# A change to a kernel

A Trainium2 kernel in Tile. Each change is traced through the code before it is run; then its result is given, and at the end why.

## The inputs

From the reference program:

~~~python
D_MODEL = 1024
BATCH = 1
SEQ = 256
DEPTH = 2
D_MIX = D_MODEL
D_RG = D_MIX // 2
RG_BLOCKS = 8
RG_BLOCK_W = D_RG // RG_BLOCKS
CONV_W = 4
RG_C = 8.0
GLA_HEADS = 4
GLA_VD = D_MIX - D_RG
GLA_KD = GLA_VD // 2
GLA_DK = GLA_KD // GLA_HEADS
GLA_DV = GLA_VD // GLA_HEADS
GLA_RANK = 16
GLA_TAU = 16.0
GLA_CHUNK = 64
D_IN = 2 * D_RG + 2 * GLA_KD + 2 * GLA_VD + GLA_RANK
D_FF = 2816
N_EXPERTS = 8
TOP_K = 2
N_DENSE = (DEPTH + 1) // 2
N_MOE = DEPTH // 2
EPS = 1e-6
kernel_name = "hybrid_rglru_gla_moe_adaln_trunk"
_drawn_inputs = setup_inputs
def setup_inputs(seed: int = 0) -> dict:
    key = jax.random.key(seed)
    ks = jax.random.split(key, 32)
    def nrm(k, shape, scale):
        return scale * jax.random.normal(k, shape, jnp.float32)
    a0 = jax.random.uniform(ks[13], (DEPTH, D_RG), jnp.float32, 0.9, 0.999)
    a_root = a0 ** (1.0 / RG_C)
    rg_lambda = jnp.log(a_root) - jnp.log1p(-a_root)
    return {
        "x": nrm(ks[0], (BATCH, SEQ, D_MODEL), 1.0),
        "c": nrm(ks[1], (BATCH, D_MODEL), 1.0),
        "ada_w": nrm(ks[2], (DEPTH, D_MODEL, 6 * D_MODEL), 0.5 * D_MODEL ** -0.5),
        "ada_b": nrm(ks[3], (DEPTH, 6 * D_MODEL), 0.01),
        "norm_mix_g": 1.0 + nrm(ks[4], (DEPTH, D_MODEL), 0.05),
        "norm_ffn_g": 1.0 + nrm(ks[5], (DEPTH, D_MODEL), 0.05),
        "w_in": nrm(ks[6], (DEPTH, D_MODEL, D_IN), D_MODEL ** -0.5),
        "rg_conv_w": nrm(ks[7], (DEPTH, CONV_W, D_RG), CONV_W ** -0.5),
        "rg_conv_b": nrm(ks[8], (DEPTH, D_RG), 0.01),
        "rg_wa": nrm(ks[9], (DEPTH, RG_BLOCKS, RG_BLOCK_W, RG_BLOCK_W), RG_BLOCK_W ** -0.5),
        "rg_ba": nrm(ks[10], (DEPTH, D_RG), 0.01),
        "rg_wx": nrm(ks[11], (DEPTH, RG_BLOCKS, RG_BLOCK_W, RG_BLOCK_W), RG_BLOCK_W ** -0.5),
        "rg_bx": nrm(ks[12], (DEPTH, D_RG), 0.01),
        "rg_lambda": rg_lambda,
        "gla_wg2": nrm(ks[14], (DEPTH, GLA_RANK, GLA_KD), GLA_RANK ** -0.5),
        "gla_bg": nrm(ks[15], (DEPTH, GLA_KD), 0.1),
        "gla_norm_g": 1.0 + nrm(ks[16], (DEPTH, GLA_DV), 0.05),
        "w_out": nrm(ks[17], (DEPTH, D_MIX, D_MODEL), D_MIX ** -0.5),
        "ffn_w1": nrm(ks[18], (N_DENSE, D_MODEL, D_FF), D_MODEL ** -0.5),
        "ffn_w3": nrm(ks[19], (N_DENSE, D_MODEL, D_FF), D_MODEL ** -0.5),
        "ffn_w2": nrm(ks[20], (N_DENSE, D_FF, D_MODEL), D_FF ** -0.5),
        "router_w": nrm(ks[21], (N_MOE, D_MODEL, N_EXPERTS), D_MODEL ** -0.5),
        "moe_w1": nrm(ks[22], (N_MOE, N_EXPERTS, D_MODEL, D_FF), D_MODEL ** -0.5),
        "moe_w3": nrm(ks[23], (N_MOE, N_EXPERTS, D_MODEL, D_FF), D_MODEL ** -0.5),
        "moe_w2": nrm(ks[24], (N_MOE, N_EXPERTS, D_FF, D_MODEL), D_FF ** -0.5),
        "final_g": 1.0 + nrm(ks[25], (D_MODEL,), 0.05),
    }
def setup_inputs(seed=0):
    import zlib
    import numpy as np
    out = dict(_drawn_inputs(seed))
    spreads = {}
    factors = {'rg_conv_b': 4.403, 'rg_ba': 64.0, 'rg_bx': 44.518, 'gla_bg': 3.915, 'gla_norm_g': 3.926}
    for name, (base, spread) in spreads.items():
        noise = np.random.default_rng([zlib.crc32(name.encode()), seed]).standard_normal(out[name].shape)
        drawn = base * np.exp(spread * noise) if base else spread * noise
        out[name] = __import__('jax').numpy.asarray(drawn.astype(out[name].dtype))
    for name, factor in factors.items():
        out[name] = (out[name] * factor).astype(out[name].dtype)
    return out
~~~

## The kernel

This version passes the check below. Parts that the changes do not touch are left out, as marked.

~~~python
from contextlib import ExitStack
import concourse.bass as bass
import concourse.tile as tile
from concourse import mybir
from concourse._compat import with_exitstack
from concourse.masks import make_identity
F32 = mybir.dt.float32
F32R = mybir.dt.float32r
BF16 = mybir.dt.bfloat16
I32 = mybir.dt.int32
AF = mybir.ActivationFunctionType
ALU = mybir.AluOpType
AX = mybir.AxisListType
PSUM = bass.MemoryType.PSUM
P = 128
H = 64
SEQ, D, DEPTH = 256, 1024, 2
NT = SEQ // P
KD = D // P
DFF = 2816
KF = DFF // P
NE = 8
EPS = 1e-6
TAU = 16.0
RAW_BUFS = 6
MORE = 4
AHEAD = 3
SPLIT_BUFS = 5
HOLD_N = {0: (1, 0, 0, 0, 3), "f": (0,), 1: (2, 0, 0, 0, 2)}
LATE_ADA = 0
X_AT = 0
AT_DENSE = 4
ON = ((False,), (False,), (True,), (True,), (True,), (True,), (False,), (False,), (False,), (True,))
FILLS = ((2, 1, 1, 1, 1, 1, 1, 1, 1, 2), (0, 0, 1, 3, 0, 0, 0, 0, 0, 0))
HOLD_E = (0, 1, 1, 1, 1)
WIDE = 3
Q = 32
TURNS = "000" + "110" * 18 + "10" * 6 + "111"
_COLS = {}
def _plan_cols():
    off = 0
    for name, n in (
        ("nmg", 16), ("nfg", 16), ("cT", 8), ("convw", 32), ("convb", 8), ("ba", 8),
        ("bx", 8), ("lam", 8), ("bg", 4), ("glag", 2), ("rw", 64), ("ab", 96),
    ):
        _COLS[name] = (off, n)
        off += n
    return off
NCOLS = _plan_cols()
# ... lines 50 to 71 left out
):
    nc = tc.nc
    pe, dve, act, pool = nc.tensor, nc.vector, nc.scalar, nc.gpsimd
    cst = ctx.enter_context(tc.tile_pool(name="cst", bufs=1))
    wk = ctx.enter_context(tc.tile_pool(name="wk", bufs=2))
    rawp = ctx.enter_context(tc.tile_pool(name="rawp", bufs=RAW_BUFS))
    splp = ctx.enter_context(tc.tile_pool(name="splp", bufs=SPLIT_BUFS))
    front = ctx.enter_context(ExitStack())
    pre = front.enter_context(tc.tile_pool(name="pre", bufs=1))
    psb = ctx.enter_context(tc.tile_pool(name="psb", bufs=2, space=PSUM))
    psm = ctx.enter_context(tc.tile_pool(name="psm", bufs=2, space=PSUM))
    banks = [front.enter_context(tc.tile_pool(name="psa", bufs=4, space=PSUM))]
    uid = [0]
    def nm(s):
        uid[0] += 1
        return f"{s}{uid[0]}"
    def pa():
        return banks[0].tile([P, 512], F32, tag="a", name=nm("pa"))
    def pb():
        return psb.tile([P, 512], F32, tag="b", name=nm("pb"))
    def pm():
        return psm.tile([P, 512], F32, tag="m", name=nm("pm"))
    def const(shape, dt, name, pl=cst):
        return pl.tile(shape, dt, tag=name, name=name)
    BANKS = (pm, pm, pa, pa)
    pools = [rawp]
    once = []
    last_load = []
    def slot():
        if once:
            pl = once.pop(0)
        else:
            pl = pools.pop(0)
            pools.append(pl)
        if callable(pl):
            return pl()
        return pl.tile([P, 2048], F32, tag="raw", name=nm("raw"))
    def load(ap):
        t = slot()
        last_load[:] = [nc.sync.dma_start(t[:], ap)]
        return t
    def split(src, n=1024):
        hi = splp.tile([P, 1024], F32R, tag="whi", name=nm("whi"))
        lo = splp.tile([P, 1024], F32R, tag="wlo", name=nm("wlo"))
        with ExitStack() as order:
            if holds:
                for i in holds.pop(0):
                    order.enter_context(tc.issue_after(i.ins))
            act.activation(hi[:, :n], src, AF.Copy)
            dve.tensor_tensor(lo[:, :n], src, hi[:, :n].bitcast(F32), op=ALU.subtract)
        return hi, lo
    holds = []
    def hold(*plan):
        holds[:] = [behind for n, *behind in plan for _ in range(n)]
    def mm3(ps, l_hi, l_lo, r_hi, r_lo, first, last):
        pe.matmul(ps, l_hi, r_hi, start=first, stop=False)
        pe.matmul(ps, l_hi, r_lo, start=False, stop=False)
        return pe.matmul(ps, l_lo, r_hi, start=False, stop=last)
# ... lines 130 to 132 left out
    def col(name, i, n=1):
        o = _COLS[name][0] + i
        return cv[:, o:o + n]
# ... lines 136 to 180 left out
    def transpose(o, i):
        return pe.transpose(o, i, ident[:i.shape[0], :i.shape[0]])
    gate_m = const([P, D], F32, "gate_m", pre)
    gate_f = const([P, D], F32, "gate_f")
# ... lines 185 to 188 left out
    def ada(layer, kind, on_dve=True, bank=pb):
        n = ("sh_m", "sc_m", "gt_m", "sh_f", "sc_f", "gt_f").index(kind)
        is_gate = kind[:2] == "gt"
        acc = pre.tile([P, D], F32, tag="acc", name=nm("acc"))
# ... lines 193 to 229 left out
        else:
# ... lines 231 to 237 left out
            row = wk.tile([P, 512], F32, tag="s", name=nm("row"))
# ... lines 239 to 243 left out
            m = cst.tile([P, KD], F32, tag=f"{kind}{layer}", name=f"{kind}{layer}")
# ... lines 245 to 255 left out
    def put(*slices):
        queue.extend([g, 4] for g in slices)
    def left():
        return sum(n for _, n in queue)
    def fill(n):
        while queue and queue[0][1] == 0:
            next(queue.pop(0)[0])
        for _ in range(n):
            todo = [q for q in queue if q[1] > 0]
            if not todo:
                break
            next(todo[0][0])
            todo[0][1] -= 1
    def rest():
        fill(left())
        fill(0)
    sums = {}
    def square(t, c):
        if c == 0:
            sums[t] = wk.tile([P, 2], F32, tag=f"ss{t}", name=nm("ss"))
        junk = wk.tile([P, 512], F32, tag="s", name=nm("junk"))
        act.activation(junk[:], xs[:, t, c * 512:(c + 1) * 512], AF.Square, accum_out=sums[t][:, c:c + 1])
    def rms(t):
        ss = sums[t]
        rs = wk.tile([P, 1], F32, tag=f"rs{t}", name=nm("rs"))
        dve.tensor_scalar(rs[:], ss[:, 0:1], ss[:, 1:2], D * EPS, op0=ALU.add, op1=ALU.add)
        pool.tensor_tensor(rs[:], rs[:], mhalf[:, 0:1], op=ALU.pow)
        return rs
    def norm(kind, layer, h_hi, h_lo, alone=False):
        turned = []
        def block(t, c):
# ... lines 287 to 290 left out
            dg = pre.tile([P, P], F32, tag=f"dg{t}", name=nm("dg"))
# ... lines 292 to 299 left out
        def modulate():
            a, b = mod["sc_" + kind, layer], mod["sh_" + kind, layer]
            marks = []
            for j in range(4):
                tv = turned[j][:].rearrange("p (k t) -> p k t", k=2)
                h = pre.tile([P, 2, SEQ], F32, tag="h32", name=nm("h32"), bufs=2)
# ... lines 306 to 316 left out
    def wide(tag):
        return pre.tile([P, KD, SEQ], F32R, tag=tag, name=nm(tag))
    def load_fill(ap, n):
        t = load(ap)
        fill(n)
        return t
    def stationary_pair(ps, unit, h_hi, h_lo):
        parts = [split(unit[:, 0:1024]), split(unit[:, 1024:2048])]
        pv = ps.rearrange("p (b t) -> p b t", b=2)
        for b in range(2):
            for k in range(KD):
                hi, lo = parts[k // 4]
                o = (k % 4) * 256 + b * P
                wh, wl = hi[:, o:o + P], lo[:, o:o + P]
                pe.matmul(pv[:, b, :], wh, h_hi[:, k, :], start=(k == 0), stop=False)
                pe.matmul(pv[:, b, :], wh, h_lo[:, k, :], start=False, stop=False)
                pe.matmul(pv[:, b, :], wl, h_hi[:, k, :], start=False, stop=(k == KD - 1))
        return pv
    def residual(units, l_hi, l_lo, gate, block, n_fill=0, keep=0):
        acc = [[pb(), pb()], [pa(), pa()]]
        n = 2 * len(units)
        def add(k0, parts, t, c):
            for i, (hi, lo) in enumerate(parts):
                k = k0 + i
                last = mm3(acc[t][c][:], l_hi[:, k, t * P:(t + 1) * P], l_lo[:, k, t * P:(t + 1) * P],
                           hi[:, c * 512:(c + 1) * 512], lo[:, c * 512:(c + 1) * 512], k == 0, k == n - 1)
            return last
        def parts_of(u):
            w = load(units[u])
            if left() > keep:
                fill(n_fill)
            return [split(w[:, i * 1024:(i + 1) * 1024]) for i in range(2)]
# ... lines 349 to 353 left out
        parts = parts_of(len(units) - 2) + parts_of(len(units) - 1)
        for t in range(NT):
            for c in range(2):
                last = add(n - 4, parts, t, c)
                s = slice(c * 512, (c + 1) * 512)
                y = pre.tile([P, 512], F32, tag="y", name=nm("y"), bufs=2)
# ... lines 360 to 363 left out
    def mixer(layer, fills, h_hi, h_lo, after_norm, next_block):
        with (tc.tile_pool(name=f"mix{layer}", bufs=1) as mp,
              tc.tile_pool(name=f"mid{layer}", bufs=1, side="right", reuse_waits="tile") as md):
            def mt(shape, name, dt=F32):
                return (mp if name in ("ee", "ur") else md).tile(shape, dt, tag=name, name=f"{name}{layer}")
# ... lines 369 to 402 left out
            def chunks(t):
                return t.rearrange("p b (c i) -> p (b c) i", i=64)
# ... lines 405 to 483 left out
            for h in range(2):
                dve.copy_predicated(st[:, h], cmask[:].unsqueeze(1).to_broadcast([P, 4, P]),
                                    sc[h][:].rearrange("p (n i) -> p n i", n=4))
            def natural(u0, dst, func):
                ps = [pa(), pa()]
                for i in range(2):
# ... lines 490 to 501 left out
            vg = cst.tile([P, NT, D], F32, tag="xn", name=nm("vg"))
# ... lines 503 to 572 left out
    def dense(layer, per_unit, h_hi, h_lo, next_block):
        fill(AT_DENSE)
        with tc.tile_pool(name="ffn", bufs=1) as fp:
            a_hi = fp.tile([P, KF, SEQ], F32R, tag="a_hi", name="a_hi")
            a_lo = fp.tile([P, KF, SEQ], F32R, tag="a_lo", name="a_lo")
            for u in range(11):
                p1, p3 = pa(), pa()
                stationary_pair(p1[:], load(f1[u]), h_hi, h_lo)
                s = wk.tile([P, 512], F32, tag="s", name=nm("s"))
# ... lines 582 to 592 left out
    def router_set():
        layer = DEPTH - 1
        A, B = mod["sc_f", layer], mod["sh_f", layer]
# ... lines 596 to 605 left out
    def router_block():
        rwa, lb = ready["rwa"], ready["lb"]
        l = const([P, NT, NE], F32, "l")
        xT = cst.tile([P, KD, SEQ], F32, tag="xn", name="xT")
# ... lines 610 to 634 left out
    def experts():
        A, B = mod["sc_f", DEPTH - 1], mod["sh_f", DEPTH - 1]
        l, rss = ready["l"], ready["rss"]
        front.close()
        banks[:] = [ctx.enter_context(tc.tile_pool(name=n, bufs=b, space=PSUM, reuse_waits="tile"))
                    for n, b in (("psi", 3), ("pso", 1))]
        ep = ctx.enter_context(tc.tile_pool(name="moe", bufs=1, reuse_waits="tile"))
        def et(shape, name, dt=F32, bufs=1):
            return ep.tile(shape, dt, tag=name, name=nm(name), bufs=bufs)
        more = ctx.enter_context(tc.tile_pool(name="more", bufs=MORE, side="right", reuse_waits="tile"))
        first = ctx.enter_context(ExitStack())
        ahead = first.enter_context(tc.tile_pool(name="ahead", bufs=AHEAD, side="right", reuse_waits="tile"))
        once.extend([ahead] * AHEAD + [more] * MORE + [rawp] * RAW_BUFS)
        once.append(lambda: cst.tile([P, 2048], F32, tag="xn", name=nm("raw")))
        once.append(lambda: et([P, 2048], "big"))
        pools[:] = [more] * MORE + [rawp] * RAW_BUFS
        t_hi, t_lo = et([P, NT, D], "t_hi", F32R), et([P, NT, D], "t_lo", F32R)
        tri8 = et([P, NE, NE], "tri8")
        pool.memset(tri8[:], 1.0)
        pool.affine_select(tri8[:], tri8[:], pattern=[[1, NE], [-1, NE]], compare_op=ALU.is_gt, fill=0.0,
                           base=0, channel_multiplier=0)
        gt_, eq_ = et([P, NT, NE, NE], "gt_"), et([P, NT, NE, NE], "eq_")
        le = l[:].unsqueeze(3).to_broadcast([P, NT, NE, NE])
        lj = l[:].unsqueeze(2).to_broadcast([P, NT, NE, NE])
        dve.tensor_tensor(eq_[:], lj, le, op=ALU.is_equal)
        dve.tensor_tensor(eq_[:], eq_[:], tri8[:].unsqueeze(1).to_broadcast([P, NT, NE, NE]), op=ALU.mult)
        dve.tensor_tensor(gt_[:], lj, le, op=ALU.is_gt)
        dve.tensor_tensor(gt_[:], gt_[:], eq_[:], op=ALU.add)
        rank = et([P, NT, NE], "rank")
        dve.tensor_reduce(rank[:], gt_[:], axis=AX.X, op=ALU.add)
        sel = et([P, NT, NE], "sel")
        dve.tensor_scalar(sel[:], rank[:], 2.0, None, op0=ALU.is_lt)
# ... lines 667 to 687 left out
        pe.matmul(pv[:, 1, :], tri[:], selb[:, 1, :], start=False, stop=True)
        pos = et([P, NT, NE], "pos")
        dve.scalar_tensor_tensor(pos[:], pv, 1.0, sel[:], op0=ALU.add, op1=ALU.mult)
        iota_i = et([P, 2, P], "h32", I32, bufs=2)[:, 0, :]
        pool.iota(iota_i, pattern=[[1, P]], base=1, channel_multiplier=0)
        iota = et([P, P], "iota")
        dve.tensor_copy(iota[:], iota_i)
        def turned(oh, dt):
            tp = pm()
            tv = tp[:, :SEQ].rearrange("p (t s) -> p t s", t=NT)
            for t in range(NT):
                transpose(tv[:, t, :], oh[:, t, :].bitcast(F32))
            o = et([P, NT, P], "oht", dt, bufs=4)
            act.activation(o[:], tv, AF.Copy)
            return o
        idx_i = et([P, NE], "idx_i", I32)
# ... lines 704 to 710 left out
        placed, ids = {}, {}
        def by_place(src, name):
            o = et([P, NE], name)
            m, eq = placed["m"], placed["eq"]
            dve.tensor_tensor(eq[:], m[:], src.unsqueeze(1).to_broadcast(sq), op=ALU.mult)
            dve.tensor_reduce(o[:], eq[:], axis=AX.X, op=ALU.add)
            return o
        def place(behind):
# ... lines 719 to 722 left out
            m, eq = (ep.tile(sq, F32, tag=n_, name=nm(n_)) for n_ in ("pm_", "pe_"))
# ... lines 724 to 737 left out
            return last
        def place_rest():
            for name, src in (("pos", pos), ("gates", gates)):
                placed[name] = [by_place(src[:, t, :], f"{name}_p{t}") for t in range(NT)]
            over_f = by_place(placed["cnt"][:], "over_f")
            dve.tensor_tensor(over_f[:], over_f[:], cap[:], op=ALU.is_gt)
            over = et([P, NE + 1], "over", I32)
            dve.tensor_copy(over[:, :NE], over_f[:])
            most = et([P, 1], "most")
            dve.tensor_reduce(most[:], over_f[:], axis=AX.X, op=ALU.max)
            dve.tensor_copy(over[:, NE:], most[:])
            past = et([P, NT, NE], "past")
            for t in range(NT):
                dve.tensor_tensor(past[:, t, :], placed["pos"][t][:], cap[:], op=ALU.subtract)
            placed.update(past=past, over=over)
        def of_place(w_, p, u):
            if p and p not in ids:
                with tc.issue_after(last_load[0].ins):
                    ids[p] = nc.values_load(placed["number"][0:1, p:p + 1], engines=(mybir.EngineType.SP,),
                                            min_val=0, max_val=NE - 1)
            return w_[0, u] if p == 0 else w_[bass.ds(ids[p], 1), u].rearrange("o p n -> (o p) n")
        def wide_place(p):
            return p < WIDE
        def slots(p):
            return P if wide_place(p) else H if p < NE - 1 else Q
        def gate_of(p, t):
            return (gates[:, t, 0:1] if p == 0 else placed["gates"][t][:, p:p + 1])
        xe = {}
        def prepare(places):
            oh = et([P, NT, 2, P], "oh", F32R)
            at = {}
            for i, p in enumerate(places):
                n = slots(p)
                lo_ = i * P + (0 if i else P - n)
                at[p] = lo_, lo_ + n
                for t in range(NT):
                    slot_of = pos[:, t, 0:1] if p == 0 else placed["pos"][t][:, p:p + 1]
                    if wide_place(p):
                        ohi = dve.tensor_scalar(oh[:, t, i, :], iota[:], slot_of, None, op0=ALU.is_equal)
                    else:
                        ohi = dve.tensor_scalar(oh[:, t, i, :].rearrange("p (i s) -> p i s", s=n),
                                                iota[:, :n].unsqueeze(1).to_broadcast([P, P // n, n]), slot_of, None,
# ... lines 780 to 801 left out
            for k in range(0, KD, 2):
                gp = pm()
                gv = gp[:, :2 * n].rearrange("p (k s) -> p k s", k=2)
                for kk in range(2):
                    for i, src in enumerate((t_hi, t_lo)):
                        for t in range(NT):
                            pe.matmul(gv[:, kk, :], src[:, t, (k + kk) * P:(k + kk + 1) * P],
                                      oh[:, t].rearrange("p i s -> p (i s)")[:, base:end],
                                      start=(i + t == 0), stop=(i + t == NT))
                for p in places:
                    r = slice(at[p][0] - base, at[p][1] - base)
                    x_hi, x_lo = xs_of[p]
                    dst = et([P, 2, P], "h32", bufs=2)[:] if wide_place(p) else x_hi[:, k:k + 2, :]
                    for kk in range(2):
                        ai = act.activation(dst[:, kk, :], gv[:, kk, r], AF.Identity,
                                            bias=B[:, k + kk:k + kk + 1], scale=A[:, k + kk:k + kk + 1])
                    if not wide_place(p):
                        continue
                    dve.tensor_copy(x_hi[:, k:k + 2, :], dst)
                    di = dve.tensor_tensor(x_lo[:, k:k + 2, :], dst, x_hi[:, k:k + 2, :].bitcast(F32),
                                           op=ALU.subtract)
                    marks.append((ai, di))
            if places[0] == 0:
                hold((HOLD_E[0],), (HOLD_E[1], expd, numbered), *((n_, *m) for n_, m in zip(HOLD_E[2:], marks)))
            for i, p in enumerate(places):
                xe[p] = (*xs_of[p], turned(oh[:, :, i, :], F32R))
        aa = {}
        def turn(p, c, a):
            n = 4 if c < 5 else 2
            tp = pm()
            tv = tp[:].rearrange("p (b s) -> p b s", b=4)
            for b in range(n):
                ti = transpose(tv[:, b, :], a[:, b * P:(b + 1) * P])
            o = slice(4 * c, 4 * c + n)
            if not aa:
                first.close()
                ap_ = ctx.enter_context(tc.tile_pool(name="inner", bufs=1, side="right", reuse_waits="tile"))
                aa["pool"] = ap_
            if c == 0 and wide_place(p):
                for h in ("a_hi", "a_lo"):
                    aa[h] = aa["pool"].tile([P, KF, P], F32R, tag=h, name=nm(h))
            if not wide_place(p):
                m = slots(p)
                if c == 0:
                    aa["a_n"] = et([P, KF, m], "big")
                g = wk.tile([P, 4, m], F32, tag="s", name=nm("g"))
                if m == H:
                    act.activation(g[:, :n, :], tv[:, :n, :H], AF.Silu)
                    dve.tensor_tensor(aa["a_n"][:, o, :], g[:, :n, :], tv[:, :n, H:], op=ALU.mult)
                    return
                both = wk.tile([P, 4, 2, m], F32, tag="s", name=nm("q"))
                tq = tv.rearrange("p b (i j s) -> p b i j s", i=2, j=2)
                act.activation(both[:, :n], tq[:, :n, :, 0, :], AF.Copy)
                dve.tensor_tensor(both[:, :n], both[:, :n], tq[:, :n, :, 1, :], op=ALU.add)
                ai = act.activation(g[:, :n, :], both[:, :n, 0, :], AF.Silu)
                di = dve.tensor_tensor(aa["a_n"][:, o, :], g[:, :n, :], both[:, :n, 1, :], op=ALU.mult)
                aa["late"] = ti, ai, di
                return
            a_hi, a_lo = aa["a_hi"], aa["a_lo"]
            aa["last"] = act.activation(a_hi[:, o, :], tv[:, :n, :], AF.Copy)
            dve.tensor_tensor(a_lo[:, o, :], tv[:, :n, :], a_hi[:, o, :].bitcast(F32), op=ALU.subtract)
        def inner_narrow(p, c):
            x_n = xe[p][0]
            m = slots(p)
            js = H // m
            ps = pa()
            n = 512 if c < 5 else 256
            nk = 4 if c < 5 else KD
            for h in range(KD // nk):
                w1, w3 = (load(of_place(w_, p, 2 * c + h)) for w_ in (m1, m3))
                for kk in range(nk):
                    k = nk * h + kk
                    for i, w in enumerate((w1, w3)):
                        r = H * i + m * (k % js)
                        pe.matmul(ps[r:r + m, :n], x_n[:, k, :], w[:, kk * n:(kk + 1) * n],
                                  start=(k < js), stop=(k >= KD - js))
            a = wk.tile([P, 512], F32, tag="s", name=nm("s"))
            act.activation(a[:, :n], ps[:, :n], AF.Copy)
            return a
        def inner(e, c):
            if not wide_place(e):
                return inner_narrow(e, c)
            x_hi, x_lo, _ = xe[e]
            p1, p3 = pa(), pa()
            if c < 5:
                n = 512
                for h in range(2):
                    for ps, w_ in ((p1, m1), (p3, m3)):
                        w = load(of_place(w_, e, 2 * c + h))
                        for j in range(2):
                            hi, lo = split(w[:, j * 1024:(j + 1) * 1024])
                            for kk in range(2):
                                k = 4 * h + 2 * j + kk
                                mm3(ps[:], x_hi[:, k, :], x_lo[:, k, :], hi[:, kk * 512:(kk + 1) * 512],
                                    lo[:, kk * 512:(kk + 1) * 512], k == 0, k == KD - 1)
            else:
                n = 256
                for ps, w_ in ((p1, m1), (p3, m3)):
                    w = load(of_place(w_, e, 10))
                    for j in range(2):
                        hi, lo = split(w[:, j * 1024:(j + 1) * 1024])
                        for kk in range(4):
                            k = 4 * j + kk
                            mm3(ps[:, :n], x_hi[:, k, :], x_lo[:, k, :], hi[:, kk * n:(kk + 1) * n],
                                lo[:, kk * n:(kk + 1) * n], k == 0, k == KD - 1)
            a = wk.tile([P, 512], F32, tag="s", name=nm("s"))
            act.activation(a[:, :n], p1[:, :n], AF.Silu)
            dve.tensor_tensor(a[:, :n], a[:, :n], p3[:, :n], op=ALU.mult)
            return a
        def outer(e, units, acc):
            if not wide_place(e):
                m = slots(e)
                js = H // m
                acc = acc or banks[1].tile([P, 512], F32, tag="o", name=nm("po"))
                for u in units:
                    w = load(of_place(m2, e, u))
                    for i in range(2):
                        k = 2 * u + i
                        for c in range(2):
                            r = H * c + m * (k % js)
                            pe.matmul(acc[r:r + m, :], aa["a_n"][:, k, :],
                                      w[:, i * 1024 + c * 512:i * 1024 + (c + 1) * 512],
                                      start=(k < js), stop=(k >= KF - js))
                return acc
            acc = acc or [pb(), pb()]
            def add(k, part, c):
                s = slice(c * 512, (c + 1) * 512)
                mm3(acc[c][:], aa["a_hi"][:, k, :], aa["a_lo"][:, k, :], part[0][:, s], part[1][:, s],
                    k == 0, k == KF - 1)
            for u in units:
                w = load(of_place(m2, e, u))
                parts = [split(w[:, i * 1024:(i + 1) * 1024]) for i in range(2)]
                if u < 10:
                    for i in range(2):
                        for c in range(2):
                            add(2 * u + i, parts[i], c)
                else:
                    for c in range(2):
                        for i in range(2):
                            add(2 * u + i, parts[i], c)
            return acc
        def scatter(e, acc):
            oht = xe[e][2]
            ob = cst.tile([P, NT, D], F32R, tag="xn", name=nm("ob"))
            def parts(i, src, gate):
                o_hi, o_lo = ob[:, i, 0:512], ob[:, i, 512:1024]
                o = wk.tile([P, 512], F32, tag="s", name=nm("o"))
                dve.tensor_tensor(o[:], src, gate, op=ALU.mult)
                act.activation(o_hi, o[:], AF.Copy)
                dve.tensor_tensor(o_lo, o[:], o_hi.bitcast(F32), op=ALU.subtract)
                return o_hi, o_lo
            def add(c, t, sp):
                s = slice(c * 512, (c + 1) * 512)
                dve.scalar_tensor_tensor(xs[:, t, s], sp[:], gate_of(e, t), xs[:, t, s], op0=ALU.mult, op1=ALU.add)
            if wide_place(e):
                for c in range(2):
                    o_hi, o_lo = parts(c, acc[c][:], gate_f[:, c * 512:(c + 1) * 512])
                    for t in range(NT):
                        sp = pm()
                        pe.matmul(sp[:], oht[:, t, :], o_hi, start=True, stop=False)
                        pe.matmul(sp[:], oht[:, t, :], o_lo, start=False, stop=True)
                        add(c, t, sp)
                return
            o_hi, o_lo = parts(0, acc[:], aa["gate_n"][:])
            for t in range(NT):
                sp = [b() for b in ((pa, pa) if t and e == NE - 1 else (pm, pm))]
                for i, o in enumerate((o_hi, o_lo)):
                    for c in range(2):
                        r = slice(H * c, H * c + H)
                        pe.matmul(sp[c][:], oht[r, t, :], o[r], start=(i == 0), stop=(i == 1))
                for c in range(2):
                    add(c, t, sp[c])
        def gate_halves(behind):
            gn = aa["gate_n"] = et([P, 512], "gate_n")
            with tc.issue_after(behind.ins):
                for i in range(2):
                    r = slice(H * i, H * i + H)
                    act.activation(gn[r], gate_f[r, i * 512:(i + 1) * 512], AF.Copy)
        def last_gain():
            fgt = aa["pool"].tile([P, NT, D], F32, tag="a_lo", name="fgt")
            act.dma_start(fgt[:, 0, :], fg.to_broadcast([P, D]))
            act.activation(fgt[:, 1, :], fgt[:, 0, :], AF.Copy, scale=32.0)
            aa["fgt"] = fgt[:, 1, :]
        def steps(p):
            for c in range(6):
                a = inner(p, c)
                def rest_of(c=c, a=a):
                    turn(p, c, a)
                    if p == 0 and c == 1:
                        place_rest()
                        gate_halves(aa["last"])
                        prepare((WIDE, WIDE + 1))
                    if c == 5 and wide_place(p) and p + 1 < WIDE:
                        prepare((p + 1,))
                    if c == 5 and not wide_place(p) and (p - WIDE) % 2 and p + 1 < NE:
                        prepare(tuple(range(p + 1, min(p + 3, NE))))
                yield rest_of
            acc = None
            for units in ((0, 1, 2, 3), (4, 5, 6, 7), (8, 9, 10)):
                acc = outer(p, units, acc)
                def rest_of(u=units[-1], acc=acc):
                    if u == 10:
                        scatter(p, acc)
                        if p == WIDE - 1:
                            last_gain()
                yield rest_of
        def all_steps(places):
            for p in places:
                yield from steps(p)
        prepare((0,))
        streams = [all_steps(range(WIDE)), all_steps(range(WIDE, NE))]
        left_over = None
        for i in map(int, TURNS):
            rest_of = next(streams[i])
            if left_over:
                left_over()
            left_over = rest_of
        left_over()
        fgt = aa["fgt"]
        fin = et([P, NT, D], "big")
        def last_norm():
            for t in range(NT):
                for c in range(2):
                    square(t, c)
                rs = rms(t)
                dve.scalar_tensor_tensor(fin[:, t, :], xs[:, t, :], rs[:], fgt, op0=ALU.mult, op1=ALU.mult)
                nc.sync.dma_start(out[t * P:(t + 1) * P, :], fin[:, t, :])
        last_norm()
        with ExitStack() as order:
            for i in (*aa["late"], last_load[0]):
                order.enter_context(tc.issue_after(i.ins))
            flag = nc.values_load(placed["over"][0:1, NE:NE + 1], min_val=0, max_val=1)
        with tc.If(flag > 0):
            for e in range(NE):
                mine = nc.values_load(placed["over"][0:1, e:e + 1], min_val=0, max_val=1)
                with tc.If(mine > 0):
                    oh = et([P, NT, P], "oh")
                    for t in range(NT):
                        dve.tensor_scalar(oh[:, t, :], iota[:], placed["past"][:, t, e:e + 1], None, op0=ALU.is_equal)
                    h = et([P, KD, P], "x_hi")
                    for q in range(2):
                        gp = pm()
                        gv = gp[:].rearrange("p (k s) -> p k s", k=4)
                        for kk in range(4):
                            k = 4 * q + kk
                            for i, src in enumerate((t_hi, t_lo)):
                                for t in range(NT):
                                    pe.matmul(gv[:, kk, :], src[:, t, k * P:(k + 1) * P].bitcast(F32), oh[:, t, :],
                                              start=(i + t == 0), stop=(i + t == NT))
                        for kk in range(4):
                            k = 4 * q + kk
                            act.activation(h[:, k, :], gv[:, kk, :], AF.Identity, bias=B[:, k:k + 1], scale=A[:, k:k + 1])
                    oht = turned(oh, F32)
                    aT = aa["pool"].tile([P, KF, P], F32, tag="a_hi", name=nm("aT"))
                    for c in range(6):
                        n = 512 if c < 5 else 256
                        nk = 4 if c < 5 else 8
                        p1, p3 = pa(), pa()
                        for hh in range(KD // nk):
                            for ps, w_ in ((p1, m1), (p3, m3)):
                                w = load(of_place(w_, e, 2 * c + hh))
                                for kk in range(nk):
                                    k = nk * hh + kk
                                    pe.matmul(ps[:, :n], h[:, k, :], w[:, kk * n:(kk + 1) * n],
                                              start=(k == 0), stop=(k == KD - 1))
                        a = wk.tile([P, 512], F32, tag="s", name=nm("s"))
                        act.activation(a[:, :n], p1[:, :n], AF.Silu)
                        dve.tensor_tensor(a[:, :n], a[:, :n], p3[:, :n], op=ALU.mult)
                        nb = n // P
                        tp = pm()
                        tv = tp[:].rearrange("p (b s) -> p b s", b=4)
                        for b in range(nb):
                            transpose(tv[:, b, :], a[:, b * P:(b + 1) * P])
                        act.activation(aT[:, 4 * c:4 * c + nb, :], tv[:, :nb, :], AF.Copy)
                    acc = [pb(), pb()]
                    for u in range(11):
                        w = load(of_place(m2, e, u))
                        for i in range(2):
                            k = 2 * u + i
                            for c in range(2):
                                pe.matmul(acc[c][:], aT[:, k, :], w[:, i * 1024 + c * 512:i * 1024 + (c + 1) * 512],
                                          start=(k == 0), stop=(k == KF - 1))
                    for c in range(2):
                        s = slice(c * 512, (c + 1) * 512)
                        o = wk.tile([P, 512], F32, tag="s", name=nm("oo"))
                        dve.tensor_tensor(o[:], acc[c][:], gate_f[:, s], op=ALU.mult)
                        for t in range(NT):
                            sp = pm()
                            pe.matmul(sp[:], oht[:, t, :], o[:], start=True, stop=True)
                            dve.scalar_tensor_tensor(xs[:, t, s], sp[:], gate_of(e, t), xs[:, t, s],
                                                     op0=ALU.mult, op1=ALU.add)
            last_norm()
    def fresh(kind, layer, alone=False):
        hs[kind, layer] = wide("wide_hi"), wide("wide_lo")
        return norm(kind, layer, *hs[kind, layer], alone)
# ... lines 1097 to 1116 left out
    def cols8(v):
        v = v.reshape(-1, P)
        return v.T
    def k_units(w, cols):
        w = w.reshape(KD, P, -1, 256)
        return w.transpose(2, 1, 0, 3).reshape(-1, P, 2048)
    def half_units(w):
        w = w.reshape(2, 4, P, -1, 512)
        return w.transpose(3, 0, 2, 1, 4).reshape(-1, P, 2048)
    def row_units(w):
        return w.reshape(-1, 2, P, 1024).transpose(0, 2, 1, 3).reshape(-1, P, 2048)
# ... lines 1128 to 1134 left out
    def win_units(w):
        return np.concatenate([
            k_units(w[:, 0:512], 512),
            k_units(w[:, 1280:1536], 256),
            k_units(w[:, 1024:1280], 256),
            half_units(w[:, 1536:2048]),
            k_units(w[:, 512:1024], 512),
            half_units(w[:, 2048:2560]),
        ])
    def moe_units(w):
        return np.concatenate([half_units(w[:, :2560]), k_units(w[:, 2560:], 256)])
# ... lines 1146 to 1164 left out
def kernel(**inputs):
# ... lines 1166 to 1173 left out
    for name, a in laid.items():
        arrays[f"in_{name}_dram"] = a
        args.append(nc.dram_tensor(f"in_{name}_dram", a.shape, _mybir.dt.from_np(a.dtype), kind="ExternalInput").ap())
    args.append(nc.dram_tensor("out_0_dram", (SEQ, D), F32, kind="ExternalOutput").ap())
# ... lines 1178 to 1182 left out
~~~

## The check

Each version is built for the chip and then run in the instruction-level simulator with its race detector on. The run must end, and the outputs must be finite and agree with the reference within bounds. A version can fail by a data race, a semaphore race, a deadlock, NaN or inf, wrong values, a read of memory that it has not written, or a refusal by the build. The simulator fills memory that was never written with NaN and refuses most reads of bytes that still belong to an earlier tile. Tile gives a tile its slot at its first write; tiles of one tag take their slots in the order in which the code first writes them, while other ready work may be reordered; a deadlock over slots is found when the kernel is built. The race detector takes semaphore waits and drains, with what follows from them, as order. Queue order serves between TensorE's matmuls and transposes, except in the row-tile case below; on another engine it does not order a compute instruction's write after an earlier compute instruction's read, whatever the distance. It also counts as data races, when nothing orders them, two engines on one PSUM bank and 32-partition quadrant, reads included; two matmuls from different row tiles of one tiling mode into one bank and quadrant; and two Pool instructions in which different Q7 cores both read or both write the same 16 partitions, the cores being counted from each operand's start partition. A wait on an engine's compute instruction covers its earlier compute instructions. Most reads of SBUF or PSUM bytes last written under another tensor's name are refused, padding included.

## Change 1, to the kernel above

~~~diff
--- before.py
+++ after.py
@@ -23,8 +23,7 @@
 EPS = 1e-6
 TAU = 16.0
 RAW_BUFS = 6
-MORE = 4
-AHEAD = 3
+MORE = 7
 SPLIT_BUFS = 5
 HOLD_N = {0: (1, 0, 0, 0, 3), "f": (0,), 1: (2, 0, 0, 0, 2)}
 LATE_ADA = 0
@@ -35,7 +34,7 @@
 HOLD_E = (0, 1, 1, 1, 1)
 WIDE = 3
 Q = 32
-TURNS = "000" + "110" * 18 + "10" * 6 + "111"
+TURNS = "00000" + "110" * 28 + "10" * 3 + "1"
 _COLS = {}
 def _plan_cols():
     off = 0
@@ -95,14 +94,10 @@
         return pl.tile(shape, dt, tag=name, name=name)
     BANKS = (pm, pm, pa, pa)
     pools = [rawp]
-    once = []
     last_load = []
     def slot():
-        if once:
-            pl = once.pop(0)
-        else:
-            pl = pools.pop(0)
-            pools.append(pl)
+        pl = pools.pop(0)
+        pools.append(pl)
         if callable(pl):
             return pl()
         return pl.tile([P, 2048], F32, tag="raw", name=nm("raw"))
@@ -642,18 +637,13 @@
         def et(shape, name, dt=F32, bufs=1):
             return ep.tile(shape, dt, tag=name, name=nm(name), bufs=bufs)
         more = ctx.enter_context(tc.tile_pool(name="more", bufs=MORE, side="right", reuse_waits="tile"))
-        first = ctx.enter_context(ExitStack())
-        ahead = first.enter_context(tc.tile_pool(name="ahead", bufs=AHEAD, side="right", reuse_waits="tile"))
-        once.extend([ahead] * AHEAD + [more] * MORE + [rawp] * RAW_BUFS)
-        once.append(lambda: cst.tile([P, 2048], F32, tag="xn", name=nm("raw")))
-        once.append(lambda: et([P, 2048], "big"))
-        pools[:] = [more] * MORE + [rawp] * RAW_BUFS
+        pools[:] = [more] * MORE + [rawp] * RAW_BUFS + [lambda: cst.tile([P, 2048], F32, tag="xn", name=nm("raw"))]
         t_hi, t_lo = et([P, NT, D], "t_hi", F32R), et([P, NT, D], "t_lo", F32R)
         tri8 = et([P, NE, NE], "tri8")
         pool.memset(tri8[:], 1.0)
         pool.affine_select(tri8[:], tri8[:], pattern=[[1, NE], [-1, NE]], compare_op=ALU.is_gt, fill=0.0,
                            base=0, channel_multiplier=0)
-        gt_, eq_ = et([P, NT, NE, NE], "gt_"), et([P, NT, NE, NE], "eq_")
+        gt_, eq_ = et([P, NT, NE, NE], "oht", bufs=4), et([P, NT, NE, NE], "oht", bufs=4)
         le = l[:].unsqueeze(3).to_broadcast([P, NT, NE, NE])
         lj = l[:].unsqueeze(2).to_broadcast([P, NT, NE, NE])
         dve.tensor_tensor(eq_[:], lj, le, op=ALU.is_equal)
@@ -688,7 +678,7 @@
         pe.matmul(pv[:, 1, :], tri[:], selb[:, 1, :], start=False, stop=True)
         pos = et([P, NT, NE], "pos")
         dve.scalar_tensor_tensor(pos[:], pv, 1.0, sel[:], op0=ALU.add, op1=ALU.mult)
-        iota_i = et([P, 2, P], "h32", I32, bufs=2)[:, 0, :]
+        iota_i = et([P, 2, P], "oht", I32, bufs=4)[:, 0, :]
         pool.iota(iota_i, pattern=[[1, P]], base=1, channel_multiplier=0)
         iota = et([P, P], "iota")
         dve.tensor_copy(iota[:], iota_i)
@@ -764,7 +754,7 @@
             return (gates[:, t, 0:1] if p == 0 else placed["gates"][t][:, p:p + 1])
         xe = {}
         def prepare(places):
-            oh = et([P, NT, 2, P], "oh", F32R)
+            oh = et([P, NT, 2, P], "ob", F32R)
             at = {}
             for i, p in enumerate(places):
                 n = slots(p)
@@ -811,7 +801,7 @@
                 for p in places:
                     r = slice(at[p][0] - base, at[p][1] - base)
                     x_hi, x_lo = xs_of[p]
-                    dst = et([P, 2, P], "h32", bufs=2)[:] if wide_place(p) else x_hi[:, k:k + 2, :]
+                    dst = wk.tile([P, 2, P], F32, tag="s", name=nm("h"))[:] if wide_place(p) else x_hi[:, k:k + 2, :]
                     for kk in range(2):
                         ai = act.activation(dst[:, kk, :], gv[:, kk, r], AF.Identity,
                                             bias=B[:, k + kk:k + kk + 1], scale=A[:, k + kk:k + kk + 1])
@@ -825,41 +815,32 @@
                 hold((HOLD_E[0],), (HOLD_E[1], expd, numbered), *((n_, *m) for n_, m in zip(HOLD_E[2:], marks)))
             for i, p in enumerate(places):
                 xe[p] = (*xs_of[p], turned(oh[:, :, i, :], F32R))
-        aa = {}
+        aa, inners = {}, {}
         def turn(p, c, a):
             n = 4 if c < 5 else 2
             tp = pm()
             tv = tp[:].rearrange("p (b s) -> p b s", b=4)
             for b in range(n):
                 ti = transpose(tv[:, b, :], a[:, b * P:(b + 1) * P])
-            o = slice(4 * c, 4 * c + n)
-            if not aa:
-                first.close()
-                ap_ = ctx.enter_context(tc.tile_pool(name="inner", bufs=1, side="right", reuse_waits="tile"))
-                aa["pool"] = ap_
-            if c == 0 and wide_place(p):
-                for h in ("a_hi", "a_lo"):
-                    aa[h] = aa["pool"].tile([P, KF, P], F32R, tag=h, name=nm(h))
             if not wide_place(p):
                 m = slots(p)
-                if c == 0:
-                    aa["a_n"] = et([P, KF, m], "big")
+                inners[p, c] = a_n = et([P, 4, m], "a_n", bufs=2)
                 g = wk.tile([P, 4, m], F32, tag="s", name=nm("g"))
                 if m == H:
                     act.activation(g[:, :n, :], tv[:, :n, :H], AF.Silu)
-                    dve.tensor_tensor(aa["a_n"][:, o, :], g[:, :n, :], tv[:, :n, H:], op=ALU.mult)
+                    dve.tensor_tensor(a_n[:, :n, :], g[:, :n, :], tv[:, :n, H:], op=ALU.mult)
                     return
                 both = wk.tile([P, 4, 2, m], F32, tag="s", name=nm("q"))
                 tq = tv.rearrange("p b (i j s) -> p b i j s", i=2, j=2)
                 act.activation(both[:, :n], tq[:, :n, :, 0, :], AF.Copy)
                 dve.tensor_tensor(both[:, :n], both[:, :n], tq[:, :n, :, 1, :], op=ALU.add)
                 ai = act.activation(g[:, :n, :], both[:, :n, 0, :], AF.Silu)
-                di = dve.tensor_tensor(aa["a_n"][:, o, :], g[:, :n, :], both[:, :n, 1, :], op=ALU.mult)
+                di = dve.tensor_tensor(a_n[:, :n, :], g[:, :n, :], both[:, :n, 1, :], op=ALU.mult)
                 aa["late"] = ti, ai, di
                 return
-            a_hi, a_lo = aa["a_hi"], aa["a_lo"]
-            aa["last"] = act.activation(a_hi[:, o, :], tv[:, :n, :], AF.Copy)
-            dve.tensor_tensor(a_lo[:, o, :], tv[:, :n, :], a_hi[:, o, :].bitcast(F32), op=ALU.subtract)
+            inners[p, c] = a_hi, a_lo = [et([P, 4, P], h, F32R, bufs=2) for h in ("a_hi", "a_lo")]
+            aa["last"] = act.activation(a_hi[:, :n, :], tv[:, :n, :], AF.Copy)
+            dve.tensor_tensor(a_lo[:, :n, :], tv[:, :n, :], a_hi[:, :n, :].bitcast(F32), op=ALU.subtract)
         def inner_narrow(p, c):
             x_n = xe[p][0]
             m = slots(p)
@@ -908,7 +889,9 @@
             act.activation(a[:, :n], p1[:, :n], AF.Silu)
             dve.tensor_tensor(a[:, :n], a[:, :n], p3[:, :n], op=ALU.mult)
             return a
-        def outer(e, units, acc):
+        def outer(e, c, acc):
+            units = range(2 * c, min(2 * c + 2, 11))
+            inn = inners.pop((e, c))
             if not wide_place(e):
                 m = slots(e)
                 js = H // m
@@ -919,14 +902,14 @@
                         k = 2 * u + i
                         for c in range(2):
                             r = H * c + m * (k % js)
-                            pe.matmul(acc[r:r + m, :], aa["a_n"][:, k, :],
+                            pe.matmul(acc[r:r + m, :], inn[:, k % 4, :],
                                       w[:, i * 1024 + c * 512:i * 1024 + (c + 1) * 512],
                                       start=(k < js), stop=(k >= KF - js))
                 return acc
             acc = acc or [pb(), pb()]
             def add(k, part, c):
                 s = slice(c * 512, (c + 1) * 512)
-                mm3(acc[c][:], aa["a_hi"][:, k, :], aa["a_lo"][:, k, :], part[0][:, s], part[1][:, s],
+                mm3(acc[c][:], inn[0][:, k % 4, :], inn[1][:, k % 4, :], part[0][:, s], part[1][:, s],
                     k == 0, k == KF - 1)
             for u in units:
                 w = load(of_place(m2, e, u))
@@ -942,9 +925,9 @@
             return acc
         def scatter(e, acc):
             oht = xe[e][2]
-            ob = cst.tile([P, NT, D], F32R, tag="xn", name=nm("ob"))
-            def parts(i, src, gate):
-                o_hi, o_lo = ob[:, i, 0:512], ob[:, i, 512:1024]
+            def parts(src, gate):
+                ob = et([P, 2, 512], "ob", F32R)
+                o_hi, o_lo = ob[:, 0, :], ob[:, 1, :]
                 o = wk.tile([P, 512], F32, tag="s", name=nm("o"))
                 dve.tensor_tensor(o[:], src, gate, op=ALU.mult)
                 act.activation(o_hi, o[:], AF.Copy)
@@ -955,14 +938,14 @@
                 dve.scalar_tensor_tensor(xs[:, t, s], sp[:], gate_of(e, t), xs[:, t, s], op0=ALU.mult, op1=ALU.add)
             if wide_place(e):
                 for c in range(2):
-                    o_hi, o_lo = parts(c, acc[c][:], gate_f[:, c * 512:(c + 1) * 512])
+                    o_hi, o_lo = parts(acc[c][:], gate_f[:, c * 512:(c + 1) * 512])
                     for t in range(NT):
                         sp = pm()
                         pe.matmul(sp[:], oht[:, t, :], o_hi, start=True, stop=False)
                         pe.matmul(sp[:], oht[:, t, :], o_lo, start=False, stop=True)
                         add(c, t, sp)
                 return
-            o_hi, o_lo = parts(0, acc[:], aa["gate_n"][:])
+            o_hi, o_lo = parts(acc[:], aa["gate_n"][:])
             for t in range(NT):
                 sp = [b() for b in ((pa, pa) if t and e == NE - 1 else (pm, pm))]
                 for i, o in enumerate((o_hi, o_lo)):
@@ -978,33 +961,34 @@
                     r = slice(H * i, H * i + H)
                     act.activation(gn[r], gate_f[r, i * 512:(i + 1) * 512], AF.Copy)
         def last_gain():
-            fgt = aa["pool"].tile([P, NT, D], F32, tag="a_lo", name="fgt")
-            act.dma_start(fgt[:, 0, :], fg.to_broadcast([P, D]))
-            act.activation(fgt[:, 1, :], fgt[:, 0, :], AF.Copy, scale=32.0)
-            aa["fgt"] = fgt[:, 1, :]
+            fgt = et([P, D], "x_lo")
+            act.dma_start(fgt[:], fg.to_broadcast([P, D]))
+            act.activation(fgt[:], fgt[:], AF.Copy, scale=32.0)
+            aa["fgt"] = fgt[:]
         def steps(p):
-            for c in range(6):
-                a = inner(p, c)
-                def rest_of(c=c, a=a):
-                    turn(p, c, a)
-                    if p == 0 and c == 1:
-                        place_rest()
-                        gate_halves(aa["last"])
-                        prepare((WIDE, WIDE + 1))
-                    if c == 5 and wide_place(p) and p + 1 < WIDE:
-                        prepare((p + 1,))
-                    if c == 5 and not wide_place(p) and (p - WIDE) % 2 and p + 1 < NE:
-                        prepare(tuple(range(p + 1, min(p + 3, NE))))
-                yield rest_of
             acc = None
-            for units in ((0, 1, 2, 3), (4, 5, 6, 7), (8, 9, 10)):
-                acc = outer(p, units, acc)
-                def rest_of(u=units[-1], acc=acc):
-                    if u == 10:
-                        scatter(p, acc)
-                        if p == WIDE - 1:
-                            last_gain()
-                yield rest_of
+            for c in range(7):
+                if c < 6:
+                    a = inner(p, c)
+                    def rest_of(c=c, a=a):
+                        turn(p, c, a)
+                        if p == 0 and c == 1:
+                            place_rest()
+                            gate_halves(aa["last"])
+                            prepare((WIDE, WIDE + 1))
+                        if c == 5 and wide_place(p) and p + 1 < WIDE:
+                            prepare((p + 1,))
+                        if c == 5 and not wide_place(p) and (p - WIDE) % 2 and p + 1 < NE:
+                            prepare(tuple(range(p + 1, min(p + 3, NE))))
+                    yield rest_of
+                if c:
+                    acc = outer(p, c - 1, acc)
+                    def rest_of(c=c, acc=acc):
+                        if c == 6:
+                            scatter(p, acc)
+                            if p == WIDE - 1:
+                                last_gain()
+                    yield rest_of
         def all_steps(places):
             for p in places:
                 yield from steps(p)
@@ -1018,7 +1002,8 @@
             left_over = rest_of
         left_over()
         fgt = aa["fgt"]
-        fin = et([P, NT, D], "big")
+        pools[:] = [pl for pl in pools if not callable(pl)]
+        fin = cst.tile([P, NT, D], F32, tag="xn", name="fin")
         def last_norm():
             for t in range(NT):
                 for c in range(2):
@@ -1035,7 +1020,7 @@
             for e in range(NE):
                 mine = nc.values_load(placed["over"][0:1, e:e + 1], min_val=0, max_val=1)
                 with tc.If(mine > 0):
-                    oh = et([P, NT, P], "oh")
+                    oh = et([P, NT, P], "ob")
                     for t in range(NT):
                         dve.tensor_scalar(oh[:, t, :], iota[:], placed["past"][:, t, e:e + 1], None, op0=ALU.is_equal)
                     h = et([P, KD, P], "x_hi")
@@ -1052,7 +1037,7 @@
                             k = 4 * q + kk
                             act.activation(h[:, k, :], gv[:, kk, :], AF.Identity, bias=B[:, k:k + 1], scale=A[:, k:k + 1])
                     oht = turned(oh, F32)
-                    aT = aa["pool"].tile([P, KF, P], F32, tag="a_hi", name=nm("aT"))
+                    acc = [pb(), pb()]
                     for c in range(6):
                         n = 512 if c < 5 else 256
                         nk = 4 if c < 5 else 8
@@ -1072,15 +1057,15 @@
                         tv = tp[:].rearrange("p (b s) -> p b s", b=4)
                         for b in range(nb):
                             transpose(tv[:, b, :], a[:, b * P:(b + 1) * P])
-                        act.activation(aT[:, 4 * c:4 * c + nb, :], tv[:, :nb, :], AF.Copy)
-                    acc = [pb(), pb()]
-                    for u in range(11):
-                        w = load(of_place(m2, e, u))
-                        for i in range(2):
-                            k = 2 * u + i
-                            for c in range(2):
-                                pe.matmul(acc[c][:], aT[:, k, :], w[:, i * 1024 + c * 512:i * 1024 + (c + 1) * 512],
-                                          start=(k == 0), stop=(k == KF - 1))
+                        aT = et([P, 4, P], "a_hi", bufs=2)
+                        act.activation(aT[:, :nb, :], tv[:, :nb, :], AF.Copy)
+                        for u in range(2 * c, min(2 * c + 2, 11)):
+                            w = load(of_place(m2, e, u))
+                            for i in range(2):
+                                k = 2 * u + i
+                                for q in range(2):
+                                    pe.matmul(acc[q][:], aT[:, k % 4, :], w[:, i * 1024 + q * 512:i * 1024 + (q + 1) * 512],
+                                              start=(k == 0), stop=(k == KF - 1))
                     for c in range(2):
                         s = slice(c * 512, (c + 1) * 512)
                         o = wk.tile([P, 512], F32, tag="s", name=nm("oo"))
~~~

### Trace

1. The hunks in order.
 - `MORE = 7`, `AHEAD` goes; the "ahead" pool (3 × 8 KiB) and the "inner" pool go.
 - `TURNS` gets a new string.
 - `slot()` loses `once`; `pools` becomes 7 `more`, 6 `rawp` and a lambda on `cst` tag "xn".
 - `gt_`, `eq_` and `iota_i` move to tag "oht" (4 bufs).
 - `oh` moves to tag "ob" (1 buf); the wide `dst` moves from "h32" to `wk` tag "s" (2 bufs).
 - `turn` writes per-chunk `a_n`, `a_hi`, `a_lo` (2 bufs each), kept in `inners`.
 - `outer` takes a chunk index; `steps` interleaves inner and outer.
 - `scatter`'s `ob` leaves "xn" for "ob", 4 KiB.
 - `fgt` takes tag "x_lo"; `fin` takes "xn" after the lambda is filtered out.
 - The fallback uses "ob", "a_hi" and an outer product inside its chunk loop.

2. Does `TURNS` match the generators? Per place: i0, i1, o0, i2, o1, i3, o2, i4, o3, i5, o4, o5, which is 12 steps. Wide needs 36, narrow 60. Zeros: 5 + 28 + 3 = 36. Ones: 56 + 3 + 1 = 60. They agree, so no `StopIteration` and no undone step.

3. Is `inners[p, c]` there when `outer` pops it? `left_over()` runs one step late. At the start: z1 is inner 0; z2 is inner 1, then `turn(0,0)`; z3 is `outer(0,0,…)`, which finds chunk 0. At the tail of a place, inner 5, outer 4, outer 5: `turn(p,5)` runs after the step that follows inner 5, before outer 5. `rest_of` binds `c`, `a`, `acc` as defaults, so later rebinding is harmless.

4. Indices: `units = range(2 * c, min(2 * c + 2, 11))`. Chunk 0 gives u 0, 1 and k 0..3; chunk 2 gives k 8..11; chunk 5 gives u 10, k 20 and 21, so `k % 4` is 0 and 1, exactly the `n = 2` blocks written. `start` at k 0 and `stop` at k 21 fall in the first and last call. No unwritten block of a chunk tile is read.

5. Is `xe` ready? `prepare((3,4))` runs in the rest of z2, after z3's main part; the first narrow step comes after z5. `prepare((1,))` runs in the rest of z10, before z13. `prepare((5,6))` runs in the rest of o22, before o25; `prepare((2,))` in the rest of z22, before z25; `prepare((7,))` in the rest of o46, before o49. All precede their readers.

6. "oht" with four slots: first written are `eq_`, `gt_`, `iota_i`, then place 0. The first three are read by early DVE work in the printed lines (lines 667 to 687 are left out). Places 3 and 4 follow, then 1: live 0, 3, 4, 1 = 4. Scatter 3 comes after z11, scatter 0 after o15. At `prepare((5,6))`: 4, 1, 5, 6 = 4. At `prepare((2,))` after o35: 1, 5, 6, 2 = 4, scatter 4 having run after z17. At place 7, scatters 5 and 1 are behind: 6, 2, 7. Four slots hold throughout.

7. Chunk tiles, two slots: chunk c+1 is turned while c may still be live; c is read by outer c before chunk c+2 is turned. Two live at most, in both streams; at a place's end outer 5 precedes the next place's first turn.

8. "ob" has one slot. In `prepare`, `oh` is last read by `turned`, inside the same call. In `scatter`, `parts` for c = 1 comes after both matmul pairs of c = 0. No two "ob" tiles need each other, so the wait is plain succession.

9. "s", two slots: could the wide `dst` starve? `prepare((1,))` runs after `turn` has read `a`, with o11 (an outer) just before; `prepare((2,))` has o35, also an outer. So no newer `a` is held, and two `dst` suffice. For place 7, `both`, `g` and a newer `a` make three. At o49/o50: `g` of chunk 0 waits for `a` of o50, which is released by the transposes of `turn(7,1)`. These depend on that `a` and a `pm` bank, not on `g`; the scheduler may bring them forward. The bank of `turn(7,0)` frees once `both` is summed. The passing kernel has the same count of three at its o37/z22, with the same release, so there is no cycle.

10. PSUM: wide `acc` holds both "b" banks from outer 0 to scatter. Place 0: z3 until the rest of z12, after o15; place 1's first outer is z15. Narrow `acc` in "pso" (1 buf): o3 until the rest of o12, next at o15. Inner products use "psi" and turns use "psm", so the long groups share no bank with their `start=True`. The Trainium skill's PSUM page says `first_mm` clears only the bank and quadrants written, which keeps them intact. Narrow quadrants `r = H * c + m * (k % js)` are unaltered.

11. "xn" in the rotation: 7 + 6 = 13 loads come first, the fourteenth takes "xn", as in the old `once` (3 + 4 + 6). `ob` no longer competes there. `pools[:] = [pl for pl in pools if not callable(pl)]` precedes `fin`, so no fallback load takes the slot while the second `last_norm` writes `fin`.

12. `fgt` on "x_lo": [P, 1024] fp32 is 4 KiB. The last wide reader is `inner(2,5)`; `last_gain` follows scatter 2, after o60. The DMA fills all of it before the in-place `activation`, and the fallback takes only "x_hi", so the gain survives. ACT issues the DMA and reads an SBUF tile: legal.

13. Space. Out: ahead/inner region 24 KiB, "big" 8, "oh" 2, "h32" 2, `gt_` and `eq_` 1 = 37 KiB. In: three more raw slots 24 KiB, `a_hi` and `a_lo` 8, `a_n` 2, "ob" 4 = 38 KiB. Growth is 1024 bytes. The whole cannot be formed because several pools' tiles are left out, so this stays a small open risk.

14. Fallback: `acc` is taken before the chunk loop; `aT` has `:nb` written; chunk 5 reads k 20, 21. The inner loop uses `q`, so `c` is not rebound within the trip. No `aa["pool"]` remains in the printed lines.

15. Holds: splits still begin in `inner(0,0)`. The marks depend on gathers and on `dst` slots that DVE frees, not on any split, so no loop arises from moving `dst`.

16. Weighing: no data, slot or value fault follows from the printed lines. The riskiest new access is the "oht" ring with its three early tiles, closed by the scatter order of step 6; next comes the three-tile "s" case, closed by the independent transposes of `turn`. The extra 1 KiB is the chief residue. The forecast is a pass.

Verdict before the run: it passes the check (chance of passing: 82 in 100).

### Result

The version passed the check.

## Why change 1 passed

A near version deadlocked:

~~~text
DeadlockException: Deadlock detected!
Tile raw1701_9122 (needed by I-9060, BassTileConditionalBlock from kernel.py::1021) is waiting for a slot of tag 'xn' of pool 'cst' (bufs=1); all of that tag's slots are held by fin_9010.
If the tiles on a line above must be live at the same time, raise bufs= for their tag or give some of them another tag.
  line 1162, in kernel: with _tile.TileContext(nc, schedule_with_timeline_sim=True) as tc:
~~~

From that version to this one:

~~~diff
--- before.py
+++ after.py
@@ -1003,4 +1003,5 @@
         left_over()
         fgt = aa["fgt"]
+        pools[:] = [pl for pl in pools if not callable(pl)]
         fin = cst.tile([P, NT, D], F32, tag="xn", name="fin")
         def last_norm():
~~~

The easiest place to break is tag "xn" of pool `cst`, which has one slot. The change puts `lambda: cst.tile([P, 2048], F32, tag="xn", ...)` into the permanent rotation, so every fourteenth `load` (7 `more`, 6 `rawp`, then the lambda) asks for that slot. It also moves `fin` there. `last_norm` writes `fin` before `tc.If(flag > 0)` and writes it again in the last `last_norm()` inside that block, so `fin` keeps the slot in between. The fallback's loads lie between those two uses, and one expert alone makes 33 of them (22 inner, 11 outer), more than a full turn of fourteen. The code closes this with `pools[:] = [pl for pl in pools if not callable(pl)]`, run before `fin` is made.

The near version lacks only that line. Its message names the pair: `raw1701_9122`, needed by the conditional block I-9060, waits for 'xn', held by `fin_9010`. The load cannot start until `fin` is released, and `fin` is not released until after the block. The rule, that a tile waits for a slot still held by a live one, is Tile's, and the message states it. The earlier kernel took "xn" for a load only once, through `once`, and kept `fin` in "big".

On a chip. No chip run of this version is shown, and a pass in the simulator leaves that open.

The trace in hindsight. The forecast was right. Step 11 decided it: it quotes the filter line and sees that fallback loads must not ask for "xn" while `fin` is in use. It speaks of the slot being taken; what the near run shows is a wait without end, found at build. The counts recompute: 36 and 60 turns, four live "oht" tiles at most, and 37 KiB out against 38 KiB in. Step 12 rests on left-out lines, since the wide tiles' "x_lo" tag is not printed. Step 13 leaves the total open; the build's acceptance settles it. The pass also settles the doubt over three "s" tiles in step 9. Step 16 ranks "oht" and "s" highest and passes over "xn", where the near version fell.

To carry over. When a one-slot tag joins a rotating list of load buffers, check every later tile on that tag that stays live across further loads, conditional blocks included, and find the line that takes the tag out of the rotation before that tile's first write.
